# A change to a kernel

A Trainium2 kernel in Tile for eight cores. Each change is traced through the code before it is run; then its result is given, and at the end why.

## The inputs

From the reference program:

~~~python
D_MODEL = 1024
BATCH = 1
SEQ = 1024
DEPTH = 2
DEC_BATCH = 1
DEC_SEQ = 512
PAST_LEN = 128
N_META = 16
HEAD_DIM = 64
BLOCK = 128
WINDOW = 128
ROPE_THETA = 10000.0
EPS = 1e-6
NEG_INF = -1e30
A_WIDTH = D_MODEL // 2
A_HEADS = A_WIDTH // HEAD_DIM
A_KV_HEADS = A_HEADS // 4
A_GROUP = A_HEADS // A_KV_HEADS
B_WIDTH = D_MODEL - A_WIDTH
B_VDIM = 2 * HEAD_DIM
B_HEADS = B_WIDTH // B_VDIM
MIX_WIDTH = A_WIDTH + B_WIDTH
A_Q = A_HEADS * HEAD_DIM
A_KV = A_KV_HEADS * HEAD_DIM
B_QK = 2 * B_HEADS * HEAD_DIM
IN_SIZES = (A_Q, A_KV, A_KV, A_WIDTH, B_QK, B_QK, B_WIDTH, B_WIDTH)
IN_WIDTH = A_Q + 2 * A_KV + A_WIDTH + 2 * B_QK + 2 * B_WIDTH
kernel_name = 'hymba_style_window_gqa_diff_attn_encoder'
_drawn_inputs = setup_float32
def setup_float32(seed: int = 0) -> dict:
    key = jax.random.key(0)
    ks = jax.random.split(key, 14)
    f32 = jnp.float32
    return {
        'x_prompt': jax.random.normal(ks[0], (BATCH, SEQ, D_MODEL), f32),
        'x_sample': jax.random.normal(ks[1], (DEC_BATCH, DEC_SEQ, D_MODEL), f32),
        'meta_tokens': jax.random.normal(ks[2], (N_META, D_MODEL), f32),
        'w_in': jax.random.normal(ks[3], (DEPTH, D_MODEL, IN_WIDTH), f32) * D_MODEL ** -0.5,
        'w_out': jax.random.normal(ks[4], (DEPTH, MIX_WIDTH, D_MODEL), f32) * MIX_WIDTH ** -0.5,
        'pre_norm_g': 1.0 + 0.02 * jax.random.normal(ks[5], (DEPTH, D_MODEL), f32),
        'post_norm_g': 1.0 + 0.02 * jax.random.normal(ks[6], (DEPTH, D_MODEL), f32),
        'sink_logits': 0.5 * jax.random.normal(ks[7], (DEPTH, A_HEADS), f32),
        'lambda_q1': 0.1 * jax.random.normal(ks[8], (DEPTH, HEAD_DIM), f32),
        'lambda_k1': 0.1 * jax.random.normal(ks[9], (DEPTH, HEAD_DIM), f32),
        'lambda_q2': 0.1 * jax.random.normal(ks[10], (DEPTH, HEAD_DIM), f32),
        'lambda_k2': 0.1 * jax.random.normal(ks[11], (DEPTH, HEAD_DIM), f32),
        'subln_g': 1.0 + 0.02 * jax.random.normal(ks[12], (DEPTH, B_VDIM), f32),
    }
def setup_float32(seed=0):
    import zlib
    import numpy as np
    out = dict(_drawn_inputs(seed))
    spreads = {}
    factors = {}
    for name, (base, spread) in spreads.items():
        noise = np.random.default_rng([zlib.crc32(name.encode()), seed]).standard_normal(out[name].shape)
        drawn = base * np.exp(spread * noise) if base else spread * noise
        out[name] = __import__('jax').numpy.asarray(drawn.astype(out[name].dtype))
    for name, factor in factors.items():
        out[name] = (out[name] * factor).astype(out[name].dtype)
    return out
def setup_inputs():
    return {k: jnp.asarray(v).astype(jnp.bfloat16) for k, v in setup_float32(0).items()}
~~~

## The kernel

This version passes the check below. Parts that the changes do not touch are left out, as marked.

~~~python
import math
from contextlib import ExitStack
import numpy as np
import ml_dtypes
import concourse.bass as bass
from concourse import mybir
from concourse.libnrt import PhysicalAddress, get_dma_mask_from_physical, logical_to_physical_core_id
F32 = mybir.dt.float32
BF = mybir.dt.bfloat16
ALU = mybir.AluOpType
ACTF = mybir.ActivationFunctionType
AX = mybir.AxisListType
# ... lines 13 to 15 left out
T = 196
# ... lines 17 to 24 left out
def _tables():
    inv = 1.0 / (10000.0 ** (np.arange(0, 64, 2, dtype=np.float32) / 64))
    out = np.zeros((8, 128, 2, T), np.float32)
# ... lines 28 to 62 left out
def emit(tc, ins, outs, tabs, safe, flag):
    tab_d, cst_d, mm_d = tabs
    nc = tc.nc
    V, A, P, G = nc.vector, nc.scalar, nc.tensor, nc.gpsimd
# ... lines 67 to 69 left out
    def after(d, trig):
        tc.add_manual_dep(
            d.ins, trig.ins.name,
            mybir.DependencyInfo(mybir.DependencyClass.Sync, mybir.DependencyReason.DATA),
            reason="dma order")
    with tc.sbuf_pool(name="const", bufs=1) as cp, \
# ... lines 76 to 86 left out
        with tc.manual_schedule():
            ends = {}
            def open_gather():
                ends["P"] = wp.tile([128, 8, 1024], BF, name="ea", tag="w_aq")
                ends["S"] = wp.tile([64, 8, 1024], BF, name="eb", tag="w_ag") if safe else wp.tile([128, 4, 1024], BF, name="eb", tag="w_bk")
                shared = [ends["P"][:], ends["S"][:]] + ([] if safe else [oka[:]])
                return stack.enter_context(tc.collective(replica_groups=GROUPS, shared_outs=shared, sems=4))
            def gather(cc, i, src, dst, whole, out):
# ... lines 95 to 99 left out
                for arm in tc.SwitchCoreId([mybir.EngineType.Pool, mybir.EngineType.SP], n=512):
# ... lines 101 to 106 left out
                    cc.remote_dma(dst(rank), src, remote_sem=cc.sems[i], pid=pa.pnc, routing_id=arm.pa.rid, dma_engine_mask=masks_[rank])
# ... lines 108 to 157 left out
            tab = cp.tile([128, 2, T], F32, name="tab")
# ... lines 159 to 169 left out
            W = {}
            def load_w(l, nm):
                off, n = w_specs[nm]
                if nm in ("aq", "ag"):
                    W[nm[1], l] = wp.tile([128, 8, 1024], BF, name=f"w_{nm}{l}", tag=f"w_{nm}")
                if nm[1] in "qg":
                    lo = 512 * (nm[0] == "b")
                    t = W[nm[1], l][:, :, lo:lo + 512]
                else:
                    t = wp.tile([128, 8, n], BF, name=f"w_{nm}{l}", tag=f"w_{nm}")
                src = w_in[l].rearrange("(k p) c -> p k c", p=128)
                W[nm, l] = t
                return [nc.sync.dma_start(out=t[:, :, :], in_=src[:, :, off:off + n])]
# ... lines 183 to 187 left out
            for nm in ("kv", "bk", "aq", "bv", "bq"):
                load_w(0, nm)
# ... lines 190 to 194 left out
            for i, nm in enumerate(("lambda_q1", "lambda_k1", "lambda_q2", "lambda_k2")):
                nc.gpsimd.dma_start(out=lamv[:, i, :], in_=ins[nm].rearrange("l d -> (l d)").partition_broadcast(128))
# ... lines 197 to 235 left out
            PAs = {s: ap.tile([128, FS[s] // 16 if s == "P" else 4, 3, 128], BF, name=f"PA{s}") for s in "PS"}
# ... lines 237 to 239 left out
            def newT(d, nm, s, l, bufs=2):
                d[s] = dp.tile([128, 8, FS[s]], BF, name=f"{nm}{s}{l}", tag=f"{nm}{s}", bufs=bufs)
                return d[s]
            for s, x, n in (("S", xb, 68), ("P", xa, 128)):
                F = FS[s]
                newT(xT, "xT", s, 0), newT(hT, "hT", s, 0), newT(sq, "sq", s, 0, 1)
                pt = acc(f"ptx{s}", BF)
                ptv = pt[:, 0:8 * F].rearrange("p (c t) -> p c t", t=F)
# ... lines 248 to 250 left out
                A.activation(sq[s][:], ptv, ACTF.Square)
                V.tensor_tensor(hT[s][:], ptv, g_b, ALU.mult)
                V.tensor_copy(xT[s][:], ptv)
            def rsqrt(out, in_, n, nparts=128, tmp=None):
                t = out if tmp is None else tmp
                A.activation(t, in_, ACTF.Ln, bias=epst[0:nparts, 0:1], scale=1.0 / n)
                A.activation(out, t, ACTF.Exp, scale=-0.5)
# ... lines 258 to 261 left out
            def small_vectors():
                vectors(16, 34)
                for l in range(2):
                    V.tensor_scalar(sublns[:, l:l + 1], vec[:, 32 + l:33 + l], 1.0 - lam_init[l], None, ALU.mult)
                lprod = cp.tile([128, 2, 2, 64], F32, name="lprod")
                V.tensor_tensor(lprod[:].rearrange("p a l d -> p a (l d)"), lamv[:, 0::2, :], lamv[:, 1::2, :], ALU.mult)
                lsum = cp.tile([128, 2, 2], F32, name="lsum")
                V.tensor_reduce(lsum[:].rearrange("p a l -> p (a l)"), lprod[:].rearrange("p a l d -> p (a l) d"), AX.X, ALU.add)
                A.activation(lsum[:], lsum[:], ACTF.Exp)
                V.tensor_tensor(nlam[:], lsum[:, 1, :], lsum[:, 0, :], ALU.subtract)
                for l in range(2):
                    V.tensor_scalar(nlam[:, l:l + 1], nlam[:, l:l + 1], -lam_init[l], None, ALU.add)
            for l in range(2):
# ... lines 275 to 299 left out
                def rope(src, n, outf, s, name):
                    F = FS[s]
                    raw = dp.tile([128, 4, F], BF, name=name + "raw", tag="raw" + s)
                    A.activation(raw[:, 0:n, :], src, ACTF.Copy)
# ... lines 304 to 314 left out
                if True:
                    nsem = [0]
                    def a2a(dst, src, pat="R p S f -> S p R f"):
                        sem = cc.sems[nsem[0]]
                        nsem[0] += 1
                        inc = cc.remote_dma_broadcast_einops(dst, src, remote_sem=sem, rearrange=pat)
                        cc.wait_inc(sem, inc, acquire=[dst])
                        return cc.last_trigger
                    done = {}
# ... lines 324 to 338 left out
                    def stage_bk(s):
                        t = proj(big(f"pbk{s}{l}")[:, 0, :], W["bk", l], 4, s)
                        def out_bk(t1, t2):
                            V.tensor_tensor(sndk[s][64:128, 0::2, :], t1[0:64], t2[0:64], ALU.add)
                            done["k", s] = V.tensor_tensor(sndk[s][64:128, 1::2, :], t1[64:128], t2[64:128], ALU.add)
                            a2a(K[s][:], sndk[s][:])
                        return rope(t, 4, out_bk, s, f"bk{s}{l}")
                    def stage_q(s, h):
                        nm = "aq" if h == 0 else "bq"
                        t = proj(big(f"pq{h}{s}{l}")[:, 0, :], W[nm, l], 4, s)
                        def out_q(t1, t2):
                            for e in range(2):
                                r = slice(64 * e, 64 * e + 64)
                                done["q" + str(h), s] = V.tensor_tensor(sndq[s][64 * h:64 * h + 64, e::2, :], t1[r], t2[r], ALU.add)
# ... lines 353 to 355 left out
                    def stage_v(s):
# ... lines 357 to 365 left out
                        def fin():
                            if s == "S":
                                V.tensor_tensor(sbv[:, 0::2, :], tv, rstd[s].unsqueeze(1).to_broadcast([128, 4, F]), ALU.mult)
                                done["v", s] = V.tensor_copy(sbv[:, 1::2, :], sbv[:, 0::2, :])
# ... lines 370 to 373 left out
                            A.activation(sv[:, :, :, 129:193], avt, ACTF.Copy, scale=rtk[s])
                            bvt = t[:, 0, :].rearrange("p (a d) -> p a d", d=128)
                            A.activation(sndv[:, 0::2, 0:128], bvt, ACTF.Copy, scale=rtk[s])
                            done["v", s] = V.tensor_copy(sndv[:, 1::2, 0:128], sndv[:, 0::2, 0:128])
# ... lines 378 to 380 left out
                    def stage_gate(s, h):
                        F = FS[s]
                        if h == 0:
                            gate[s] = dp.tile([128, 8, F], BF, name=f"gate{s}{l}", tag=f"gate{s}", bufs=1)
                        t = proj(big(f"pg{h}{s}{l}")[:, 0, :], W["ag" if h == 0 else "bg", l], 4, s)
                        F = FS[s]
                        def fin(split=False):
                            z = dp.tile([128, 4, F], BF, name=f"z{s}{l}{h}", tag="z" + s)
                            e = dp.tile([128, 4, F], F32, name=f"e{s}{l}{h}", tag="e" + s, bufs=1)
                            V.tensor_tensor(z[:], t, rstd[s].unsqueeze(1).to_broadcast([128, 4, F]), ALU.mult)
                            V.tensor_scalar(e[:], z[:], -40.0, None, ALU.max)
                            A.activation(e[:], e[:], ACTF.Exp, scale=-1.0)
                            A.activation(e[:], e[:], ACTF.Ln, bias=epst[:, 1:2])
                            sg = dp.tile([128, 4, F], BF, name=f"sg{s}{l}{h}", tag="sg" + s)
                            def fin1():
                                A.activation(sg[:], e[:], ACTF.Exp, scale=-1.0)
                                return fin2
                            def fin2():
                                V.tensor_tensor(gate[s][:, 4 * h:4 * h + 4, :], sg[:], z[:], ALU.mult)
                            return fin1 if split else fin1()
                        return fin
# ... lines 402 to 404 left out
                    def unpack(dst, src, n):
                        V.tensor_copy(dst[:, 0:512].rearrange("p (r t) -> p r t", t=64), src[0:n, :, 0:64])
                        V.tensor_copy(dst[:, 512:640].rearrange("p (r t) -> p r t", t=16), src[0:n, :, 52:68])
# ... lines 408 to 411 left out
                    def operands_S():
                        for j0, n in ((0, 4), (4, 1)):
                            pt = acc(f"pvt{l}{j0}", BF)
                            ptv = pt[:].rearrange("p (c t) -> p c t", t=256)
# ... lines 416 to 419 left out
                            if j0 == 0:
                                A.activation(VBs[:, 0:4, 0:128], ptv[:, :, 0:128], ACTF.Copy)
# ... lines 422 to 443 left out
                    def put(s, half, dst0, dst1, src, rl, n):
# ... lines 445 to 452 left out
                        done["o" + half, s] = m
                    def send_o(s, half):
                        dst = (ra if half == "A" else rb)[s]
                        return a2a(dst[0:128 if s == "P" else 64], so[half, s][:])
# ... lines 457 to 474 left out
                    def maxima(h, s):
# ... lines 476 to 481 left out
                        pt = misc(f"pmx{h}{s}{l}", BF)
                        ptv = pt[:].rearrange("p (c t) -> p c t", t=128)
# ... lines 484 to 493 left out
                        if h == "A":
                            esq[s] = dp.tile([128, 8], F32, name=f"esq{s}{l}", tag="esq")
                            A.activation(esq[s][:, 0:nb], mb[:, 0:nb], ACTF.Exp, scale=-SC, bias=sinkf[:, l:l + 1])
# ... lines 497 to 499 left out
                    def steps_A(s):
                        nb = NB[s]
                        ro = 0 if s == "P" else 8
                        so["A", s] = dp.tile([128 if s == "P" else 64, 8, 64], BF, name=f"soA{s}{l}", tag=f"soA{s}", bufs=1)
# ... lines 504 to 515 left out
                        def scores(j0):
# ... lines 517 to 528 left out
                            A.activation(PA[:, j0:j0 + 2].rearrange("p j d t -> p j (d t)"), t[:, :, 0:384], ACTF.Exp, scale=SC)
# ... lines 530 to 533 left out
                        def scores_m():
# ... lines 535 to 542 left out
                            A.activation(PAm[:], t[:, 0:ng, :].rearrange("p a t -> p (a t)"), ACTF.Exp, scale=SC)
# ... lines 544 to 557 left out
                    def steps_B(s):
                        nb = NB[s]
                        ro = 12 if s == "P" else 20
                        so["B", s] = dp.tile([128 if s == "P" else 64, 8, 128], BF, name=f"soB{s}{l}", tag=f"sndq{s}" if s == "P" else "soBS", bufs=1)
                        ntile = (nb + 2) // 3
                        accs, first, pbs = {}, {}, {}
                        def scores(j):
                            if safe and j == 0:
                                maxima("B", s)
                            t = big(f"sb{l}{s}{j}")
                            for h in range(nb // 4):
                                if safe and j == nb:
                                    meta_scores(t[:, h, :], "B", s, 4 * h)
                                else:
                                    P.matmul(t[:, h, :], ksrc(s, j), qsrc("B", s, 4 * h, 4 * h + 4), start=True, stop=True)
                                for i in range(4):
                                    submax(t[:, h, 128 * i:128 * i + 128], "B", s, 4 * h + i)
                            pb = dp.tile([128, 1024], BF, name=f"pb{l}{s}{j}", tag="pb", bufs=3)
                            A.activation(pb[:, 0:nb * 128], t[:, 0:nb // 4, :].rearrange("p a t -> p (a t)"), ACTF.Exp, scale=SC)
                            pbs[j] = pb
                        def outputs(j):
                            for b in range(nb):
                                g, i = divmod(b, 3)
                                if j == 0 and i == 0:
                                    accs[g] = acc(f"ob{l}{s}{g}")
                                m = P.matmul(accs[g][:, 129 * i:129 * i + 129], pbs[j][:, 128 * b:128 * b + 128], vsrc("B", s, j),
                                             start=(j == 0 and i == 0), stop=(j == nb), skip_group_check=True)
                                if j == nb and (i == 2 or b == nb - 1):
                                    n = i + 1
                                    v = accs[g][:, 0:129 * n].rearrange("p (b c) -> p b c", c=129)
                                    rl = rls[:, ro + 3 * g:ro + 3 * g + n]
                                    V.reciprocal(rl, v[:, :, 128])
                                    put(s, "B", 3 * g, 3 * g + n, v[:, :, 0:128], rl, n)
                            if j == nb:
                                send_o(s, "B")
                        return [(lambda j=j: scores(j), lambda j=j: outputs(j)) for j in range(nb + 1)]
                    def pipeline(steps, extra={}):
                        for i in range(len(steps) + 2):
                            if i < len(steps):
                                steps[i][0]()
                            if i in extra:
                                extra[i]()
                            if i >= 2:
                                steps[i - 2][1]()
                    def step_metas():
                        groups = []
                        esm = es if not safe else dp.tile([16, 4], F32, name="esm", tag="esm")
                        def safe_scores():
# ... lines 606 to 609 left out
                            for p in range(2):
                                ms = misc(f"ms{p}")
                                col = gi = 0
                                for h, w in (("B", 129), ("A", 65)):
                                    for s in "PS":
# ... lines 615 to 617 left out
                                        for j in (range(NB[s] + 1) if h == "B" else (0, NB[s])):
# ... lines 619 to 627 left out
                                            tl.append((j, col))
                                            col += 16
                                        gi += 1
                                        if p == 1:
                                            groups.append((h, w, s, tl))
                                if p == 0:
                                    pt = acc("pmxm", BF)
                                    ptv = pt[:].rearrange("p (c t) -> p c t", t=128)
# ... lines 636 to 642 left out
                                    A.activation(esm[:], mbm[:], ACTF.Exp, scale=-SC, bias=sinkf[0:16, l:l + 1])
                            A.activation(PQ[:, 0:288], ms[:, 0:288], ACTF.Exp, scale=SC)
                        def scores():
# ... lines 646 to 649 left out
                            for h, w in (("B", 129), ("A", 65)):
                                for s in "PS":
# ... lines 652 to 654 left out
                                    for j in (range(NB[s] + 1) if h == "B" else (0, NB[s])):
                                        P.matmul(ms[:, col:col + 16], ksrc(s, j), qm, start=True, stop=True)
                                        tl.append((j, col))
                                        col += 16
                                    groups.append((h, w, s, tl))
                            A.activation(PQ[:, 0:288], ms[:, 0:288], ACTF.Exp, scale=SC)
# ... lines 661 to 688 left out
                    def owner_diff(s):
                        n = FS[s] if (l == 0 or s == "P") else 64
                        b = rb[s]
                        dd = dp.tile([128, 4, 128], F32, name=f"dd{l}{s}", tag="dd", bufs=1)
                        V.scalar_tensor_tensor(dd[0:n], b[0:n, 1::2, :], nlam[0:n, l:l + 1], b[0:n, 0::2, :], ALU.mult, ALU.add)
                        dsq = dp.tile([128, 4, 128], F32, name=f"dsq{l}{s}", tag="dsq", bufs=1)
                        A.activation(dsq[0:n], dd[0:n], ACTF.Square)
                        dss = dp.tile([128, 4], F32, name=f"dss{l}{s}", tag="dss")
                        dn = dp.tile([128, 4, 128], BF, name=f"dn{l}{s}", tag="dn")
                        ow[s] = dn
                        def fin():
                            V.tensor_reduce(dss[0:n], dsq[0:n], AX.X, ALU.add)
                            rsqrt(dss[0:n], dss[0:n], 128, n)
                            return lambda: V.tensor_tensor(dn[0:n], dd[0:n], dss[0:n].unsqueeze(2).to_broadcast([n, 4, 128]), ALU.mult)
                        return fin
                    def owner_TA(s):
                        n = 128
                        og[s] = dp.tile([128, 8, FS[s]], BF, name=f"og{s}{l}", tag=f"og{s}", bufs=1)
                        pt = misc(f"pta{s}{l}", BF)
                        ptv = pt[:].rearrange("p (c t) -> p c t", t=128)
                        a2 = ra[s][0:n].rearrange("p r d -> p (r d)")
                        for c in range(4):
                            P.transpose(ptv[:, c, 0:n], a2[:, 128 * c:128 * c + 128], ident[0:n, 0:n])
                        return lambda: V.tensor_tensor(og[s][:, 0:4, 0:n], ptv[:, 0:4, 0:n], gate[s][:, 0:4, 0:n], ALU.mult)
                    def owner_TB(s):
                        n = 128
                        pt = misc(f"ptb{s}{l}", BF)
                        ptv = pt[:].rearrange("p (c t) -> p c t", t=128)
                        for c in range(4):
                            P.transpose(ptv[:, c, 0:n], ow[s][0:n, c, :], ident[0:n, 0:n])
                        return lambda: V.scalar_tensor_tensor(og[s][:, 4:8, 0:n], ptv[:, 0:4, 0:n], sublns[:, l:l + 1], gate[s][:, 4:8, 0:n], ALU.mult, ALU.mult)
                    def owner_T(s):
                        n = FS[s] if (l == 0 or s == "P") else 64
                        og[s] = dp.tile([128, 8, FS[s]], BF, name=f"og{s}{l}", tag=f"og{s}", bufs=1)
                        pt = misc(f"pt{s}{l}", BF)
                        ptv = pt[:].rearrange("p (c t) -> p c t", t=128)
                        a2 = ra[s][0:n].rearrange("p r d -> p (r d)")
                        for c in range(4):
                            P.transpose(ptv[:, c, 0:n], a2[:, 128 * c:128 * c + 128], ident[0:n, 0:n])
                        for c in range(4):
                            P.transpose(ptv[:, 4 + c, 0:n], ow[s][0:n, c, :], ident[0:n, 0:n])
                        def fin():
                            V.tensor_tensor(og[s][:, 0:4, 0:n], ptv[:, 0:4, 0:n], gate[s][:, 0:4, 0:n], ALU.mult)
                            V.scalar_tensor_tensor(og[s][:, 4:8, 0:n], ptv[:, 4:8, 0:n], sublns[:, l:l + 1], gate[s][:, 4:8, 0:n], ALU.mult, ALU.mult)
                        return fin
                    class Out:
                        def __init__(self, s, l=l):
                            self.s, self.l, self.F = s, l, FS[s] if l == 0 else 64
                            F = self.F
                            self.sq = dp.tile([128, 8, F], BF, name=f"sqo{s}{l}", tag=f"sq{s}", bufs=1)
                            self.pog = dp.tile([128, 8, F], BF, name=f"pog{s}{l}", tag=f"pog{s}", bufs=1)
                            if s == "S":
                                t = big(f"po{s}{l}")
                                self.banks = [t[:, b, 0:4 * F].rearrange("p (c t) -> p c t", t=F) for b in range(2)]
                            else:
                                self.banks = [acc(f"po{s}{l}{b}")[:].rearrange("p (c t) -> p c t", t=F) for b in range(2)]
                        def mm(self, k0, k1):
                            for k in range(k0, k1):
                                for c in range(8):
                                    P.matmul(self.banks[c // 4][:, c % 4, :], W["out", self.l][:, k, 128 * c:128 * c + 128], og[self.s][:, k, 0:self.F],
                                             start=(k == 0 and c % 4 == 0), stop=(k == 7), skip_group_check=True)
                        def evac(self):
                            for b in range(2):
                                c = slice(4 * b, 4 * b + 4)
                                g0 = 16 + 8 * self.l + 4 * b
                                A.activation(self.sq[:, c, :], self.banks[b], ACTF.Square)
                                V.tensor_tensor(self.pog[:, c, :], self.banks[b], vec[:, g0:g0 + 4].unsqueeze(2).to_broadcast([128, 4, self.F]), ALU.mult)
                        def total(self):
                            s, l, F = self.s, self.l, self.F
                            pso = misc(f"pso{s}{l}")
                            for c in range(8):
                                P.matmul(pso[:, 0:F], ones, self.sq[:, c, :], start=(c == 0), stop=(c == 7))
                            rs2f = dp.tile([128, F], F32, name=f"rs2f{s}{l}", tag=f"rs2f{s}", bufs=1)
                            self.rs = dp.tile([128, F], BF, name=f"rs2{s}{l}", tag=f"rs2{s}", bufs=1)
                            rsqrt(self.rs[:], pso[:, 0:F], 1024, tmp=rs2f[:])
                            return self.fin
                        def fin(self):
                            s, l, F = self.s, self.l, self.F
                            xo, x1 = xT[s], newT(xT, "xT", s, l + 1)
                            if l == 0:
                                newT(hT, "hT", s, 1), newT(sq, "sq", s, 1, 1)
                            for c in (slice(0, 4), slice(4, 8)):
                                V.tensor_tensor(self.pog[:, c, :], self.pog[:, c, :], self.rs[:].unsqueeze(1).to_broadcast([128, 4, F]), ALU.mult)
                                V.tensor_tensor(x1[:, c, 0:F], self.pog[:, c, :], xo[:, c, 0:F], ALU.add)
                                if l == 0:
                                    A.activation(sq[s][:, c, :], x1[:, c, :], ACTF.Square)
                                    V.tensor_tensor(hT[s][:, c, :], x1[:, c, :], vec[:, 8 + c.start:8 + c.stop].unsqueeze(2).to_broadcast([128, 4, F]), ALU.mult)
                    x1s = {}
                    def to_tokens(dst, s):
                        n = 128 if s == "P" else 64
# ... lines 779 to 785 stand in the diff
                        t = [acc(f"py{h}") for h in range(2)]
                        def mms(h, k0):
                            for k in range(k0, k0 + 4):
                                P.matmul(t[h][:], og["P"][:, k, :], wo[:, k, 512 * h:512 * h + 512], start=(k == 0), stop=(k == 7))
                        mms(0, 0), mms(1, 0)
# ... lines 791 to 798 stand in the diff
                        for h in range(2):
                            A.activation(jk[:, 512 * h:512 * h + 512], t[h][:], ACTF.Square, accum_out=yss[:, h:h + 1])
                        V.tensor_tensor(yss[:, 0:1], yss[:, 0:1], yss[:, 1:2], ALU.add)
                        rsqrt(yss[:, 0:1], yss[:, 0:1], 1024)
                        def half(h):
                            c = slice(512 * h, 512 * h + 512)
                            if h == 0:
                                V.scalar_tensor_tensor(yn[:, c], t[h][:], yss[:, 0:1], pgb[:, c], ALU.mult, ALU.mult)
                                A.activation(jk[:, 512:1024], t[1][:], ACTF.Copy, scale=yss[:, 0:1])
                            else:
                                V.tensor_tensor(yn[:, c], jk[:, c], pgb[:, c], ALU.mult)
                            V.tensor_tensor(ys["P"][:, c], yn[:, c], x1s["P"][:, c], ALU.add)
                        return half
                    def run(items):
                        pend = []
                        for it in list(items) + [None] * 3:
                            new = [it() if it else None]
                            pend = [f for f in [g() for g in pend] + new if callable(f)]
                    def k_(f, *a):
                        return lambda: f(*a)
                    def with_loads(f, args, key, *loads):
                        def go():
                            g = f(*args)
                            def h():
                                r = g()
                                for nm in loads:
                                    for d in (load_wout(l) if nm == "out" else load_w(l, nm)):
                                        after(d, done[key])
                                return r
                            return h
                        return go
                    attn = steps_A("S") + steps_B("S")
                    if l == 0:
                        prenorm("S"), prenorm("P")
                        def opS():
                            unpack_S()
                            operands_S()
                            A.activation(es[:], sinkt[:], ACTF.Exp)
                        run([k_(stage_kv, "S"), k_(stage_kv, "P"), k_(stage_bk, "S"), k_(stage_bk, "P"),
                             k_(stage_q, "S", 0), k_(stage_q, "P", 0), with_loads(stage_v, ("S",), ("v", "S"), "ag"), k_(stage_v, "P"),
                             k_(stage_q, "S", 1), opS])
# ... lines 840 to 847 stand in the diff
                            pend.append(stage_gate("P", 0))
                            flush()
                        def flush():
                            pend[:] = [f for f in [g() for g in pend] if callable(f)]
                        gp = {}
                        def at(k, f):
# ... lines 854 to 861 stand in the diff
                            after(load_w(1, nm)[0], done["oB", "P"])
                        ogA = owner_TA("P")
                        g1 = g1(True)
                        ogA()
                        d = owner_diff("P")
                        stack.close()
                        opened.append(open_collective(1))
                        g1 = g1()
                        oS = Out("S")
                        oS.mm(0, 8)
# ... lines 872 to 881 stand in the diff
                        oP.evac()
                    else:
                        prenorm("S")
                        run([k_(stage_kv, "S"), k_(stage_bk, "S"), (lambda oP=oP: oP.total()), k_(stage_q, "S", 0), k_(stage_v, "S"), k_(stage_q, "S", 1)])
                        prenorm("P")
                        def q0P():
                            g = stage_q("P", 0)
                            def fin():
                                unpack_S()
                                g()
                            return fin
                        run([k_(stage_kv, "P"), k_(stage_bk, "P"), q0P, with_loads(stage_v, ("P",), ("v", "P"), "ag"), operands_S])
                        last = with_loads(stage_q, ("P", 1), ("q1", "P"), "bg")()
                        def loads1():
                            for d in load_wout(1):
                                after(d, done["oB", "S"])
                        x1s["P"] = ap.tile([128, 1024], BF, name="x1P", tag="xa")
                        attn += steps_A("P") + steps_B("P")
                        pend = []
                        def gates_S():
                            pend.append(stage_gate("S", 0))
                            pend.append(stage_gate("S", 1))
                            flush()
                        def flush():
                            pend[:] = [f for f in [g() for g in pend] if callable(f)]
                        gp = {}
                        def at(k, f):
                            def go():
                                gp[k] = f()
# ... lines 911 to 917 stand in the diff
                        eb, ea = ends["S"], ends["P"]
                        g1 = stage_gate("P", 1)
                        g1 = g1(True)
                        d = owner_diff("P")
                        g1 = g1()
                        oS = Out("S")
                        oS.mm(0, 8)
# ... lines 925 to 934 stand in the diff
                        oS.fin()
                        ys["S"] = ap.tile([64, 1024], BF, name="yS", tag="xb")
                        half = pyA(lambda: to_tokens(ys["S"], "S"))
                        if safe:
                            gather(cc, 1, ys["S"][:], None, eb[:], outs[1][0].rearrange("(r p) d -> p r d", p=64))
                        else:
                            gather(cc, 1, ys["S"][:], lambda r: eb[64 * (r % 2):64 * (r % 2) + 64, r // 2, :], eb[:], outs[1][0].rearrange("(a q) d -> q a d", q=128))
                        for i in range(2):
                            half(i)
                            c = slice(512 * i, 512 * i + 512)
                            gather(cc, 2 * i, ys["P"][:, c], lambda r: ea[:, r, c], ea[:, :, c], outs[0][0].rearrange("(r p) d -> p r d", p=128)[:, :, c])
                        if not safe:
                            count()
            stack.close()
~~~

## The check

Each version is built for the chip and then run in the instruction-level simulator with its race detector on. The run must end, and the outputs must be finite and agree with the reference within bounds. A version can fail by a data race, a semaphore race, a deadlock, NaN or inf, wrong values, a read of memory that it has not written, or a refusal by the build. The simulator fills memory that was never written with NaN and refuses most reads of bytes that still belong to an earlier tile. Tile gives a tile its slot at its first write; tiles of one tag take their slots in the order in which the code first writes them, while other ready work may be reordered; a deadlock over slots is found when the kernel is built. The race detector takes semaphore waits and drains, with what follows from them, as order. Queue order serves between TensorE's matmuls and transposes, except in the row-tile case below; on another engine it does not order a compute instruction's write after an earlier compute instruction's read, whatever the distance. It also counts as data races, when nothing orders them, two engines on one PSUM bank and 32-partition quadrant, reads included; two matmuls from different row tiles of one tiling mode into one bank and quadrant; and two Pool instructions in which different Q7 cores both read or both write the same 16 partitions, the cores being counted from each operand's start partition. A wait on an engine's compute instruction covers its earlier compute instructions. Most reads of SBUF or PSUM bytes last written under another tensor's name are refused, padding included.

## Change 1, to the kernel above

~~~diff
--- before.py
+++ after.py
@@ -779,7 +779,7 @@
                         pt = acc("x1t" + s, BF)
                         for c in range(8):
                             P.transpose(pt[0:n, 128 * c:128 * c + 128], xT[s][:, c, 0:n], ident)
-                        A.activation(dst[:], pt[0:n, :], ACTF.Copy)
+                        V.tensor_copy(dst[:], pt[0:n, :])
                     def out1():
                         wo = W["out", 1]
                         ys["P"] = ap.tile([128, 1024], BF, name="yP")
@@ -791,8 +791,8 @@
                         return lambda hook: out1b(t, mms, hook)
                     def out1b(t, mms, hook):
                         mms(0, 4)
+                        hook()
                         mms(1, 4)
-                        hook()
                         yss = dp.tile([128, 2], F32, name="yss", tag="yss")
                         jk = dp.tile([128, 1024], BF, name="jkP", tag="pb", bufs=3)
                         yn = dp.tile([128, 1024], BF, name="ynP", tag="yn", bufs=1)
@@ -840,8 +840,8 @@
                         last = with_loads(stage_q, ("P", 1), ("q1", "P"), "bg", "out")()
                         def loads1():
                             for nm in ("kv", "bk", "aq"):
-                                after(load_w(1, nm)[0], done["oB", "S"])
-                        attn += steps_A("P") + step_metas() + steps_B("P")
+                                after(load_w(1, nm)[0], done["oA", "P"])
+                        attn += step_metas() + steps_A("P") + steps_B("P")
                         pend = []
                         def gates_a():
                             pend.append(stage_gate("S", 0))
@@ -854,8 +854,8 @@
                             def go():
                                 gp[k] = f()
                             return go
-                        pipeline(attn, {0: last, 1: gates_a, 3: flush, 10: loads1, 12: lambda: pend.append(stage_gate("S", 1)), 13: flush,
-                                        14: lambda: (flush(), small_vectors()), 16: at("d", lambda: owner_diff("S")()), 17: lambda: gp["d"](),
+                        pipeline(attn, {0: last, 1: gates_a, 3: flush, 8: small_vectors, 11: lambda: pend.append(stage_gate("S", 1)), 12: flush,
+                                        13: flush, 16: loads1, 17: at("d", lambda: owner_diff("S")()), 18: lambda: gp["d"](),
                                         20: at("T", k_(owner_T, "S")), 21: lambda: gp["T"]()})
                         g1 = stage_gate("P", 1)
                         for nm in ("bv", "bq"):
@@ -872,10 +872,10 @@
                         d = d()
                         g1()
                         d()
-                        oS.evac()
                         oP = Out("P")
                         oP.mm(0, 4)
                         owner_TB("P")()
+                        oS.evac()
                         oS.total()
                         oP.mm(4, 8)
                         oS.fin()
@@ -911,7 +911,7 @@
                             return go
                         pipeline(attn, {0: last, 8: gates_S, 9: flush, 10: lambda: (flush(), loads1()), 12: lambda: to_tokens(x1s["P"], "P"),
                                         13: at(0, k_(stage_gate, "P", 0)), 14: at(0, lambda: gp[0]()), 15: lambda: gp[0](),
-                                        18: at("d", lambda: owner_diff("S")()), 19: lambda: (gp["d"](), owner_TA("P")()), 20: at("T", k_(owner_T, "S")),
+                                        15: at("d", lambda: owner_diff("S")()), 16: lambda: gp["d"](), 19: lambda: owner_TA("P")(), 20: at("T", k_(owner_T, "S")),
                                         21: lambda: gp["T"]()})
                         stack.close()
                         cc = open_gather()
@@ -925,10 +925,9 @@
                         d = d()
                         g1()
                         d()
+                        pyA = out1()
+                        owner_TB("P")()
                         oS.evac()
-                        pyA = out1()
-                        ogB = owner_TB("P")
-                        ogB()
                         if not safe:
                             check(cc)
                         oS.total()
~~~

### Trace

1. Hunks in diff order.
 - 779: `to_tokens` evacuates a bf16 PSUM tile (`acc("x1t"+s)`) with VectorE instead of ScalarE, into `x1s["P"]` or `ys["S"]`.
 - 791: `hook()` moves between `mms(0, 4)` and `mms(1, 4)`; touches the `acc` banks `py0`, `py1`, `x1tS`.
 - 840: the layer 0 weight loads depend on `done["oA", "P"]` instead of `done["oB", "S"]`; `step_metas()` goes before `steps_A("P")`.
 - 854: layer 0 extras are renumbered (`small_vectors` 8, gate S/1 at 11 to 13, `loads1` 16, `owner_diff("S")` 17 and 18).
 - 872: layer 0 `oS.evac()` moves after `oP.mm(0, 4)` and `owner_TB("P")()`.
 - 911: layer 1 extras: `owner_diff("S")` moves to 15 and 16, and `owner_TA("P")` stands alone at 19.
 - 925: layer 1 `oS.evac()` moves after `out1()` and `owner_TB("P")()`.

2. Hunk 779. Is `V.tensor_copy(dst[:], pt[0:n, :])` legal? The PSUM page of the Trainium skill says VectorE reads PSUM at any dtype on an element-aligned address. The output is SBUF, there is a single tensor input, and both sides are n by 1024. It closes.

3. Hunk 791. `mms(0, 0), mms(1, 0)` opened `t[0]` and `t[1]`. With or without the move, `t[0]`, `t[1]` and `x1tS` are all live before the first `A.activation(jk..., t[h][:], ...)`. So the hook needs no more banks than before. `mms(1, 4)` continues the accumulation of `t[1]` after transposes into another tile; two live tiles never share a PSUM bank, so those transposes clear no has_written bits of `t[1]`. It closes.

4. Hunk 840, counts. `NB` is 4 for S and 8 for P, as the shapes `FS[s] // 16 if s == "P" else 4` and `nb // 4` suggest. `steps_B` returns nb + 1 steps, 5 and 9. `steps_A` works on `PA[:, j0:j0 + 2]` plus `scores_m`; its return line is left out, and 3 and 5 steps fit.
 With one meta step, the layer 0 indices are A(S) 0-2, B(S) 3-7, metas 8, A(P) 9-13, B(P) 14-22. `pipeline` runs `extra[i]()` before `steps[i - 2][1]()`. The last outputs of A(P), step 13, are traced at trip 15. `loads1` at trip 16 then finds `done["oA", "P"]`. Two meta steps would put that write after the lookup, in the same trip. The return of `step_metas` is left out, so this stays a small open risk.

5. Hunk 854. `pend.append(stage_gate("S", 1))` at 11 leaves `fin`; `flush` at 12 runs `fin()`, which goes through `fin1()` and returns `fin2`; `flush` at 13 runs `fin2`. The gate is complete, long before `owner_T` at 20. `small_vectors` at 8 writes `nlam` and `sublns`, and `owner_diff("S")` reads `nlam` at 17. At 17, `owner_diff("S")()` runs the `fin` and stores the lambda; 18 runs it. Writers precede readers. It closes.

6. Hunk 872. `oS.evac()` reads the two banks that `oS.mm(0, 8)` filled in `big("poS0")`. Between the old and new place come `Out("P")` (two `acc` tiles) and `owner_TB` (a `misc` tile), neither taken from `big`. `oS.total()` reads `self.sq` after `evac`. It closes.

7. Hunk 911. The dictionary literal after the change reads, in order: `13: at(0, k_(stage_gate, "P", 0)), 14: at(0, lambda: gp[0]()), 15: lambda: gp[0](),` and then `15: at("d", lambda: owner_diff("S")()), 16: lambda: gp["d"](), 19: ...`. Does key 15 occur twice? Yes. Python raises no error for that; the later value replaces the earlier. So `15: lambda: gp[0]()` does not exist at run time, and trip 15 runs only the `owner_diff`.

8. What was the lost call? Run by hand:
 - Trip 13: `gp[0] = stage_gate("P", 0)`. As h == 0, `gate["P"]` becomes a new tile `gateP1` of tag `gateP`, `bufs=1`. The matmuls go to `pg0P1`. The value stored is `fin`.
 - Trip 14: `gp[0] = gp[0]()`. `fin` with `split=False` writes `z` and `e`, then calls `fin1()`, which writes `sg` and returns `fin2`. `gp[0]` is `fin2`.
 - Trip 15, old code: `fin2()` issues `V.tensor_tensor(gate[s][:, 4 * h:4 * h + 4, :], sg[:], z[:], ALU.mult)`, the write of `gateP1[:, 0:4, :]`.
 - Trip 15, new code: not issued.

9. Does another line call that `fin2`? `flush` walks `pend`, which holds only the S gates in layer 1; `gp[0]` is named at 13, 14 and the lost 15 only. After the pipeline, `g1 = stage_gate("P", 1)` has h = 1, so it makes no new gate tile and its `fin2` writes chunks 4 to 8 only. Nothing else printed writes chunks 0 to 4 of `gateP1`.

10. Who reads them? Trip 19 runs `owner_TA("P")()`, whose lambda is `V.tensor_tensor(og[s][:, 0:4, 0:n], ptv[:, 0:4, 0:n], gate[s][:, 0:4, 0:n], ALU.mult)` with n = 128. `gate["P"]` at that point is `gateP1`. Is trip 19 reached? With 3 + 5 + 5 + 9 = 22 steps the pipeline makes 24 trips, 0 to 23, so yes.
 At that trip `gateP1` has had no write at all: chunks 4 to 8 come from `g1`, traced after the pipeline. Tile gives a slot at the first write, so the read concerns a tile without any written byte. The bytes of the `gateP` slot were last written as `gateP0` in layer 0, under another tile's name. Either way the access is a read of memory that this tile never wrote.

11. Could it instead end as wrong values or NaN? Finite stale values would need the check to accept bytes of `gateP0`, and it refuses such a read. NaN would need the read to pass and the fill to flow on into `og["P"]`; the unwritten read itself comes first. A slot deadlock would need a waiting writer; here the missing write is not issued anywhere.

12. The rest of hunk 911. `owner_diff("S")` at 15 needs `rb["S"]`, sent by the last outputs of B(S), step 7, at trip 9. It ends at 16 with the write of `dn`, and `owner_T("S")` reads it at 20. Tags `dd` and `dsq` with `bufs=1` are reused by `owner_diff("P")` only after the pipeline. These lines are sound.

13. Hunk 925. `out1()` issues `mms(0, 0), mms(1, 0)`, reading `og["P"][:, 0:4, :]`, the very chunks that step 10 leaves dependent on the unwritten gate. `owner_TB("P")()` writes chunks 4 to 8 before the later `mms(0, 4)`. `oS.evac()` still precedes `oS.total()`. No new fault.

14. Weighing. The duplicate key 15 removes the only write of `gateP1[:, 0:4, :]`, on every schedule, and `owner_TA("P")` then reads those bytes. The open question of the meta step count in step 4 is only possible. The forecast is a failure by a read of memory that was never written under that tile, found at the `owner_TA("P")` multiply in layer 1.

Verdict before the run: it reads memory that it has not written, or goes out of bounds (chance of passing: 3 in 100).

### Result

The version read memory that it had not written, or went out of bounds.

~~~text
concourse.bass_interp.WorkerFailure: Worker process crashed during simulation: 1 (exit code 1), 2 (exit code 1), 3 (exit code 1), 4 (exit code 1), 5 (exit code 1)
Worker 1 raised RuntimeError: Attempt to read data for sbuf tensor gateP1_2174 (id: 232) accessed memory that's potentially conflicting with
- gateP0_742 (line 384, id: 102)
~~~

## Trying a fix

Steps 7 to 10 found this fault. `gateP1_2174` (id 232) is their unwritten layer 1 gate; `gateP0_742` (id 102), allocated at line 384, is the earlier holder of its slot. One key 15 must run both calls. Layer 0's keys are all distinct.

~~~diff
--- before.py
+++ after.py
@@ -911,6 +911,6 @@
                             return go
                         pipeline(attn, {0: last, 8: gates_S, 9: flush, 10: lambda: (flush(), loads1()), 12: lambda: to_tokens(x1s["P"], "P"),
-                                        13: at(0, k_(stage_gate, "P", 0)), 14: at(0, lambda: gp[0]()), 15: lambda: gp[0](),
-                                        15: at("d", lambda: owner_diff("S")()), 16: lambda: gp["d"](), 19: lambda: owner_TA("P")(), 20: at("T", k_(owner_T, "S")),
+                                        13: at(0, k_(stage_gate, "P", 0)), 14: at(0, lambda: gp[0]()),
+                                        15: lambda: (gp[0](), at("d", lambda: owner_diff("S")())()), 16: lambda: gp["d"](), 19: lambda: owner_TA("P")(), 20: at("T", k_(owner_T, "S")),
                                         21: lambda: gp["T"]()})
                         stack.close()
~~~

Trip 15 again writes `gate["P"][:, 0:4, :]`, four trips before `owner_TA("P")` reads it, and then starts `owner_diff("S")` as the change intended. The restored multiply is the first write of `gateP1`, so it takes that tile's slot, at the trip where it stood before the change, and the tag's order, `gateP0` and then `gateP1`, keeps standing. The remaining risk is a second fault behind the stopped run, such as a race from the earlier `step_metas()` or from the moved `oS.evac()`. The printed lines show none, so a pass is likely. Chance of passing: 90 in 100.

The patched version passed the check.

The run confirms the patched line: the layer 1 gate has its write again, and the patched version passes, though it was not run on a chip. It cures the fault and keeps every hunk; none was tested alone. The try's "One key 15 must run both calls" is too strong: `fin2` could also run under a key from 16 to 18, still before `owner_TA("P")` at 19.

## Why change 1 failed

The deciding rule, that most reads of bytes still belonging to an earlier tile are refused, comes from the check. Before the change, key 15 stood once and its call wrote chunks 0 to 3 of the gate. By the code a chip would be harmed too (not run): chunks 0 to 3 of `og["P"]` would be a product with whatever the slot held.

The trace in hindsight. The forecast was right, and steps 7 to 10 decided it. The result settles step 10's "Either way": the refused bytes belonged to `gateP0`, as its second account had it. Step 10's "no write at all" concerns the order of tracing, and holds, since `g1 = stage_gate("P", 1)` is traced after the pipeline.

Steps 4 and 10 rested on left-out lines for the return values of `steps_A` and `step_metas` and for `NB`. The patched version still has the edits that step 4 doubted, so that doubt is settled for the check.

To carry over. When a change renumbers entries in a dictionary literal of callables, check each key for a repeat, and follow each staged closure through every call up to the one that writes its tile.
